# A change to a kernel

A Trainium2 kernel in Tile. Each change is traced through the code before it is run; then its result is given, and at the end why.

## The inputs

From the reference program:

~~~python
D_MODEL = 1024
BATCH = 1
SEQ = 512
DEPTH = 1
LRU_WIDTH = 1024
LRU_HEADS = 16
LRU_HEAD_DIM = LRU_WIDTH // LRU_HEADS
LRU_CONV = 4
LRU_C = 8.0
HYENA_WIDTH = 1024
HYENA_ORDER = 2
HYENA_CONV = 3
FILTER_EMB = 33
FILTER_BANDS = (FILTER_EMB - 1) // 2
FILTER_HIDDEN = 64
DECAY_FAST = 0.3
DECAY_SLOW = 1.5
DECAY_TARGET = 1e-2
N_BRANCHES = 2
IN_COLS = 2 * LRU_WIDTH + (HYENA_ORDER + 1) * HYENA_WIDTH + N_BRANCHES * D_MODEL
N_EXPERTS = 16
CAPACITY_FACTOR = 2
D_FF_EXPERT = 2 * D_MODEL
EPS = 1e-6
kernel_name = "hybrid_rglru_hyena_ecmoe_encoder"
~~~

The reference program's inputs, by name, type and shape:

~~~text
x: float32 [1, 512, 1024]
g_mix: float32 [1, 1024]
w_in: float32 [1, 1024, 7168]
conv_a_w: float32 [1, 4, 1024]
conv_a_b: float32 [1, 1024]
lru_w_r: float32 [1, 2, 16, 64, 64]
lru_b_r: float32 [1, 2, 1024]
lru_w_i: float32 [1, 2, 16, 64, 64]
lru_b_i: float32 [1, 2, 1024]
lru_lambda: float32 [1, 2, 1024]
w_a_out: float32 [1, 1024, 1024]
conv_b_w: float32 [1, 3, 3072]
conv_b_b: float32 [1, 3072]
filt_w1: float32 [1, 33, 64]
filt_b1: float32 [1, 64]
filt_w2: float32 [1, 64, 64]
filt_b2: float32 [1, 64]
filt_w3: float32 [1, 64, 4096]
filt_freq: float32 [1, 2, 64]
filt_bias: float32 [1, 2, 1024]
w_b_out: float32 [1, 1024, 1024]
w_o: float32 [1, 1024, 1024]
g_ffn: float32 [1, 1024]
w_router: float32 [1, 1024, 16]
w_gate: float32 [1, 16, 1024, 2048]
w_up: float32 [1, 16, 1024, 2048]
w_down: float32 [1, 16, 2048, 1024]
g_final: float32 [1024]
~~~

## The kernel

This version passes the check below. Parts that the changes do not touch are left out, as marked.

~~~python
import heapq
import math
from contextlib import ExitStack
import numpy as np
import concourse.bass as bass
import concourse.tile as tile
from concourse import mybir
from concourse._compat import with_exitstack
F32 = mybir.dt.float32
F32R = mybir.dt.float32r
I32 = mybir.dt.int32
AF = mybir.ActivationFunctionType
# ... lines 13 to 16 left out
S = 512
D = 1024
NE = 16
# ... lines 20 to 22 left out
KT = D // 128
CV = {}
_o = 0
for _n, _w in (("g_mix", 8), ("ca_w", 32), ("ca_b", 8), ("b_r", 16), ("b_i", 16), ("lam", 16),
               ("cb_w", 72), ("cb_b", 24), ("fbias", 16), ("g_ffn", 8)):
    CV[_n] = (_o, _w)
    _o += _w
# ... lines 30 to 56 stand in the diff
        self.t = 0
        self.n = 0
        self.q = []
    def at(self, lag, fn):
        heapq.heappush(self.q, (self.t + lag, self.n, fn))
        self.n += 1
    def tick(self):
        self.t += 1
        self.run()
    def run(self):
        while self.q and self.q[0][0] <= self.t:
            heapq.heappop(self.q)[2]()
    def flush(self):
        while self.q:
            self.tick()
def win(ap, dims, off=0):
    return bass.AP(tensor=ap.tensor, offset=ap.offset + off, ap=[list(ap.ap[0])] + [list(d) for d in dims])
@with_exitstack
def block_kernel(ctx, tc, A, out, dbg=None):
    nc = tc.nc
    V, P, T, G, SY = nc.vector, nc.scalar, nc.tensor, nc.gpsimd, nc.sync
# ... lines 78 to 80 left out
    def open_(*names):
        for nm in names:
            side, tags = POOLS[nm]
            opened[nm] = tc.alloc_tile_pool(name=nm, bufs=1, side=side, reuse_waits="tile")
            for t, n in tags.items():
                where[t] = (opened[nm], n)
    def close_(*names):
        for nm in names:
            opened.pop(nm).release()
    dram = ctx.enter_context(tc.tile_pool(name="dr", bufs=1, space=DRAM))
    cnt = [0]
    def t_(shape, dt=F32, nm="t"):
        cnt[0] += 1
        pool, n = where[nm]
        return pool.tile(shape, dt, name=f"{nm}{cnt[0]}", tag=nm, bufs=n)
    def act(out, in_, func=AF.Copy, **kw):
        P.activation(out=out, in_=in_, func=func, **kw)
    def tt(e, out, a, b, op):
        e.tensor_tensor(out=out, in0=a, in1=b, op=op)
    def stt(out, a, s, b, op0, op1):
        V.scalar_tensor_tensor(out=out, in0=a, scalar=s, in1=b, op0=op0, op1=op1)
    def f(ap):
        return ap.bitcast(F32)
    def dump(nm, ap):
        if nm in dbg:
            SY.dma_start(out=dbg[nm], in_=ap)
    df = Defer()
    psx = ExitStack()
    psp = psx.enter_context(tc.tile_pool(name="ps", bufs=8, space=PSUM))
# ... lines 110 to 116 stand in the diff
    ident = t_([128, 128], nm="ident")
    P.dma_start(out=ident, in_=A["ident"])
    cv = t_([128, NCV], nm="cv")
    P.dma_start(out=cv, in_=A["cvec"])
    fpar = t_([128, 4], nm="fpar")
    P.dma_start(out=fpar, in_=A["fpar"])
    zT = t_([33, S], nm="zT")
    P.dma_start(out=zT, in_=A["zT"])
    w1 = t_([33, 64], nm="w1")
    P.dma_start(out=w1, in_=A["fw1"])
    w2 = t_([64, 128], nm="w2")
    P.dma_start(out=w2, in_=A["fw2"])
# ... lines 129 to 131 left out
    def cvr(nm):
        o, w = CV[nm]
        return cv[:, o:o + w]
    wlist = []
    for i in range(8):
        wlist.append(("w_in", 2048 + i * 128))
    for i in range(8):
        wlist.append(("w_in", 3072 + i * 128))
    for i in range(8):
        wlist.append(("w_in", 4096 + i * 128))
# ... lines 142 to 153 stand in the diff
        i = wst["raw"]
        if i >= len(wlist):
            return
        wst["raw"] += 1
        src, c0 = wlist[i]
        r = t_([128, KT, 128], nm="wr")
        SY.dma_start(out=r, in_=A[src][:, c0:c0 + 128].rearrange("(k p) c -> p k c", p=128))
        wraw[i] = r
# ... lines 162 to 172 left out
    def proj(hi, lo):
        h, l = wsp.pop(wst["use"])
        wst["use"] += 1
        p = ps_()
        n = 0
        for a, b in ((h, hi), (l, hi), (h, lo)):
            for k in range(KT):
                T.matmul(p, lhsT=a[:, k, :], rhs=b[k], start=(n == 0), stop=(n == 23))
                n += 1
        return p
    def slot():
        w_raw()
        w_prep()
# ... lines 186 to 217 stand in the diff
        u = t_([128, n], nm="ru")
        V.tensor_scalar(m, ssq, 1.0 / D, EPS, op0=ALU.mult, op1=ALU.add)
        act(r, m, AF.Sqrt)
        V.reciprocal(out=r, in_=r)
        tt(V, u, r, r, ALU.mult)
# ... lines 223 to 233 left out
    hT2 = t_([128, 2, KT, S], F32R, nm="hT2")
    hTh = [hT2[:, 0, k, :] for k in range(KT)]
    hTl = [hT2[:, 1, k, :] for k in range(KT)]
    for k in range(KT):
        p = ps_()
        for i in range(4):
# ... lines 240 to 367 stand in the diff
        stt(o[:, 1:S], p[:, 0:S - 1], cvs("cb_w", ch), o[:, 1:S], ALU.mult, ALU.add)
        stt(o[:, 0:S - 1], p[:, 1:S], cvs("cb_w", 48 + ch), o[:, 0:S - 1], ALU.mult, ALU.add)
        return o
    eoT = {}
    def fold(z):
        eo = t_([128, 2, 256], nm="eo")
# ... lines 374 to 376 left out
    def eo_trans(n, i, eo):
        key = (n, i // 2)
        if i % 2 == 0:
            eoT[key] = (t_([128, 4, 256], F32R, nm="eoh"), t_([128, 4, 256], F32R, nm="eol"))
        hi, lo = eoT[key]
        p = ps_()
        for q in range(4):
            T.transpose(p[:, q * 128:(q + 1) * 128], eo[:, q // 2, (q % 2) * 128:(q % 2 + 1) * 128], ident)
        pv = p.rearrange("p (q c) -> p q c", q=4)
        c0 = (i % 2) * 128
# ... lines 387 to 393 stand in the diff
    Ks, Y = {}, {}
    def k_load(n, j):
        kv = kd[n, j].rearrange("p (a b) -> p a b", a=4)
# ... lines 397 to 403 stand in the diff
        hi, lo = eoT.pop((n, j))
        k = Ks.pop((n, j))
        ys = []
        for fc in range(4):
            p = ps_()
            for q in range(2):
                tab = (FC, FS)[q]
# ... lines 411 to 416 left out
            def post(p=p, fc=fc):
                pr = t_([128, 2, 512], nm="pr")
                tt(V, pr, win(p, [[0, 2], [1, 512]]), win(k[fc], [[256, 2], [1, 512]]), ALU.mult)
                y = t_([128, 2, 256], nm="y")
                tt(G, y, pr[:, :, 0:256], pr[:, :, 256:512], ALU.add)
                yh = t_([128, 512], F32R, nm="yh")
                yl = t_([128, 512], F32R, nm="yl")
                yv = y.rearrange("p a b -> p (a b)")
                act(yh, yv)
                tt(V, yl, yv, f(yh), ALU.subtract)
                ys.append((yh, yl))
            post()
        Y[n, j] = ys
    def inv(n, i):
        ys = Y[n, i // 2]
        p = ps_()
        for q in range(2):
            tab = (IC, IS)[q]
            m = 0
            for a, b in ((0, 0), (1, 0), (0, 1)):
                for fc in range(4):
                    c0 = (1 - q) * 256 + (i % 2) * 128
# ... lines 439 to 443 left out
    def inv_post(n, i, p):
        qs = t_([128, 256], nm="qs")
# ... lines 446 to 448 left out
        tt(V, y[:, 255::-1], p[:, 0:256], qs, ALU.subtract)
        stt(y, zt.pop((n, i)), cvs("fbias", n * 8 + i), y, ALU.mult, ALU.add)
        z = t_([128, S], nm="z")
        tt(G, z, y, gt.pop((n, i)), ALU.mult)
        if n == 0:
            zt[1, i] = z
# ... lines 455 to 486 stand in the diff
        df.at(1, lambda: inv_post(n, i, p))
# ... lines 488 to 559 stand in the diff
            P.dma_start(out=bd[h * 64:h * 64 + 64, :, h * 64:h * 64 + 64],
                        in_=A["lru_wg"][i, h].rearrange("p (g c) -> p g c", g=4))
        slot()
        p = proj(hTh, hTl)
        def post():
            xa = t_([128, S], nm="xa")
            act(xa, p, AF.Identity, scale=cvs("ca_w", 16 + i), bias=cvs("ca_b", i))
            stt(xa[:, 2:S], p[:, 0:S - 2], cvs("ca_w", i), xa[:, 2:S], ALU.mult, ALU.add)
            stt(xa[:, 1:S], p[:, 0:S - 1], cvs("ca_w", 8 + i), xa[:, 1:S], ALU.mult, ALU.add)
# ... lines 569 to 575 stand in the diff
        def post():
            u = t_([128, S], nm="gu")
            act(u, p, AF.Square)
            c1 = math.sqrt(2.0 / math.pi)
            V.tensor_scalar(u, u, c1 * 0.044715, c1, op0=ALU.mult, op1=ALU.add)
            tt(V, u, u, p, ALU.mult)
# ... lines 582 to 595 stand in the diff
        slot()
        p = proj(hTh, hTl)
        def post():
            t = t_([128, S], nm="tg")
# ... lines 600 to 626 stand in the diff
            r = t_([128, KT, 128], nm="wr")
            c0 = q * 256 + j * 128
            SY.dma_start(out=r, in_=A["w_o"][:, c0:c0 + 128].rearrange("(k p) c -> p k c", p=128))
# ... lines 630 to 660 stand in the diff
    P.dma_start(out=slotc, in_=A["slotc"])
    rt = t_([16, 2048], nm="rt")
    sel = rt[:, 0:1024].rearrange("e (p c) -> e p c", p=8)
    P.dma_start(out=sel, in_=A["sel"].rearrange("e (p c) -> e p c", p=8))
    gff = t_([128, D], nm="gff")
    P.dma_start(out=gff, in_=A["g_ffn_b"])
    wr = t_([128, KT, NE], nm="wrt")
    P.dma_start(out=wr, in_=A["w_router"].rearrange("(k p) e -> p k e", p=128))
    wq = []
    for pr in range(8):
# ... lines 671 to 674 left out
    wtile = {}
    wn = [0]
    def e_load(q=SY):
        i = wn[0]
        if i >= len(wq):
# ... lines 680 to 686 stand in the diff
        else:
# ... lines 688 to 707 stand in the diff
            for a, b in ((mh, 0), (mh, 1), (ml, 0)):
                for k in range(KT):
# ... lines 710 to 753 stand in the diff
        T.transpose(p[0:16, i * 128:(i + 1) * 128], aff[:, i, :], ident)
    V.tensor_copy(affT, p[0:16])
    work = t_([16, S], nm="work")
    m8 = t_([16, 8], nm="m8")
    src = affT
    for r in range(8):
        V.max(out=m8, in_=src)
        V.match_replace(out=work, in_to_replace=m8, in_values=src, imm_value=-1.0)
        src = work
    msk = t_([16, S], nm="msk")
    posm = rt[:, 1536:2048]
# ... lines 765 to 771 stand in the diff
    p = ps_()
    for i in range(4):
        T.transpose(p[:, i * 16:(i + 1) * 16], posm[:, i * 128:(i + 1) * 128], ident[0:16, 0:16])
# ... lines 775 to 782 stand in the diff
        cnt[0] += 1
        return ps2.tile(list(shape), F32, name=f"q{cnt[0]}", tag=tag, bufs=bufs)
    def gather(pr):
        pm = t_([128, 4, 128], nm="pm")
# ... lines 787 to 791 left out
        for b in range(2):
            p = p2("m", 2)
            for k in range(4):
                kk = 4 * b + k
# ... lines 796 to 803 left out
        T.matmul(pa, lhsT=sel[:, pr, :], rhs=affT, start=True, stop=True)
        T.matmul(pb, lhsT=sel[:, pr, :], rhs=posm, start=True, stop=True)
# ... lines 806 to 827 left out
    def down_part(pr, c, s, acc):
# ... lines 829 to 832 left out
        st = t_([128, 4, 128], nm="sT")
        act(st.rearrange("p j c -> p (j c)"), p)
        wa, wb = wtile.pop(("w_down", ea, c)), wtile.pop(("w_down", eb, c))
# ... lines 836 to 843 left out
    def scatter(pr, ye, sc, done=None):
# ... lines 845 to 860 left out
    for pr in range(8):
# ... lines 862 to 877 left out
    SY.dma_start(out=gfin, in_=A["g_fin_b"])
    down_part(*prev)
    ye = ye_of(prev[3])
    sf = t_([128, 4], nm="sf")
    def done(i):
        o = hh[:, i, :]
        act(o, xm[:, i, :], AF.Square, accum_out=sf[:, i:i + 1])
        r = rstd_of(sf[:, i:i + 1], 1)
# ... lines 886 to 892 stand in the diff
    L = S
    tl = np.linspace(0.0, 1.0, L, dtype=f32)
    w = (f32(2.0 * math.pi / L) * np.arange(L, dtype=f32)).astype(f32)[:, None]
    fb = np.linspace(1e-4, 15, 16, dtype=f32)[None, :]
    a = (w * fb).astype(f32)
    z = np.concatenate([tl[:, None], np.cos(a), -np.sin(a)], axis=-1).astype(f32)
    dl = np.abs(np.linspace(math.log(1e-2) / 1.5, math.log(1e-2) / 0.3, 1024, dtype=f32))
    decay = np.exp(-(tl[:, None] * dl[None, :]).astype(f32)).astype(f32)
    fr = np.arange(256)
# ... lines 902 to 913 left out
    return {
        "ident": np.eye(128, dtype=f32),
        "zT": np.ascontiguousarray(z[t].T),
        "decay": np.ascontiguousarray(decay[t]),
# ... lines 918 to 925 stand in the diff
    g = {k: np.asarray(v) for k, v in inp.items()}
    def ch(v):
        return v.reshape(-1, 128).T
    cvec = np.concatenate([ch(g["g_mix"]), ch(g["conv_a_w"]), ch(g["conv_a_b"]), ch(g["lru_b_r"]), ch(g["lru_b_i"]),
# ... lines 930 to 957 left out
~~~

## The check

Each version is built for the chip and then run in the instruction-level simulator with its race detector on. The run must end, and the outputs must be finite and agree with the reference within bounds. A version can fail by a data race, a semaphore race, a deadlock, NaN or inf, wrong values, a read of memory that it has not written, or a refusal by the build. The simulator fills memory that was never written with NaN and refuses most reads of bytes that still belong to an earlier tile. Tile gives a tile its slot at its first write; tiles of one tag take their slots in the order in which the code first writes them, while other ready work may be reordered; a deadlock over slots is found when the kernel is built.

## Change 1, to the kernel above

~~~diff
--- before.py
+++ after.py
@@ -30,27 +30,28 @@
 NCV = _o
 POOLS = {
     "base": ("left", dict(ident=1, cv=1, fpar=1, l8=1, l16=1, hb=1, quarter=1, sp=4, spi=1, ssq=1, rm=2, rr=2, ru=2,
-                          iota=1, slotc=1, ssq2=1, aff=1, mx=1, sm=1, m8=1, pT=1, sf=1)),
-    "A": ("left", dict(hT2=1, wr=4, wh=2, wl=2)),
-    "zz": ("left", dict(z=10)),
+                          iota=1, slotc=1, ssq2=1, aff=1, mx=1, sm=1, m8=1, pT=1, sf=1, wrt=1, dmy=1, gw=1, lg=1)),
+    "A": ("right", dict(hT2=1, wr=4, wh=2, wl=2)),
+    "bx": ("left", dict(bd=2, xa=2)),
+    "zz": ("left", dict(z=9, gx=4)),
     "S": ("left", dict(Sh=1, Sl=1, S0=1)),
     "F0": ("right", dict(x=4, junk=1, zT=1, w1=1, w2=1, sa=1, sk=1, s=2)),
-    "F": ("left", dict(KCh=1, KCl=1, KSh=1, KSl=1, tr=1, wf=1, wb=1, wc=2, wst=2, EDh=8, EDl=8, ed=3, bs=2, Kt=3, dec=4)),
-    "H": ("left", dict(FCh=1, FCl=1, FSh=1, FSl=1, ICh=1, ICl=1, ISh=1, ISl=1, tr=1, K=5, yh=5, yl=5, eoh=2, eol=2,
-                       pr=2, y=2, qs=2, yt=2, eo=3, gx=4)),
-    "mA": ("left", dict(mA=8, tg=4)),
+    "F": ("left", dict(dec=4, wf=1, wb=1, wc=2, wst=4, ed=3, KCh=1, KCl=1, KSh=1, KSl=1, pr=1, EDh=6, EDl=6, bs=2,
+                       kr=3, ki=2)),
+    "H": ("left", dict(FCh=1, FCl=1, FSh=1, FSl=1, ICh=1, ICl=1, ISh=1, ISl=1, K=5, yh=5, yl=5, eoh=2, eol=2,
+                       pr=2, y=2, qs=2, yt=2, eo=2)),
+    "mA": ("left", dict(mA=8, tg=7)),
     "hA": ("left", dict(hAh=8, hAl=8)),
-    "L": ("left", dict(bd=2, la=4, le=4, li=4, lh=4, xa=2, gu=3)),
-    "pers": ("right", dict(xm=1, rt=1, gff=1, wrt=1)),
+    "L": ("left", dict(la=4, le=4, li=4, lh=4, gu=3)),
     "m": ("right", dict(mh=8, ml=8)),
-    "wo0": ("right", dict(woh0=1, wol0=1)),
     "z2": ("left", dict(z2h=8, z2l=8, zr=2)),
-    "wo1": ("right", dict(wr=4, woh1=1, wol1=1, xr=1, jk=1)),
-    "we0": ("left", dict(we0=5)),
+    "pers": ("left", dict(xm=1, rt=1, gff=1)),
+    "xo": ("right", dict(xr=7)),
+    "we0": ("left", dict(we0=4)),
     "T": ("right", dict(hh=1, xe=2, pm=1, sc=2, sg=2, sT=2, ye=1)),
-    "rout": ("right", dict(hT=1, work=1, msk=1)),
+    "rout": ("right", dict(work=1, msk=1)),
     "we1": ("left", dict(we1=2)),
-    "we2": ("left", dict(we2=1)),
+    "we2": ("left", dict(we2=2)),
 }
 class Defer:
     def __init__(self):
@@ -110,7 +111,12 @@
     def ps_():
         cnt[0] += 1
         return psp.tile([128, 512], F32, name=f"ps{cnt[0]}", tag="ps")
-    open_("base", "A", "zz", "S", "F0")
+    open_("base", "A", "bx", "zz", "S", "F0")
+    dmy = t_([128, 1], nm="dmy")
+    V.memset(dmy, 1.0)
+    def preload(func):
+        act(dmy, dmy, func)
+    preload(AF.Sqrt)
     xt = [t_([128, D], nm="x") for _ in range(4)]
     for i in range(4):
         SY.dma_start(out=xt[i], in_=A["x"][i * 128:(i + 1) * 128, :])
@@ -142,12 +148,13 @@
     for i in range(8):
         wlist.append(("w_in", i * 128))
         wlist.append(("w_in", 1024 + i * 128))
-    for i in range(8):
-        wlist.append(("w_in", 5120 + i * 128))
-        wlist.append(("w_a_out", i * 128))
-    for i in range(8):
-        wlist.append(("w_in", 6144 + i * 128))
-        wlist.append(("w_b_out", i * 128))
+    for g0, wo_ in ((5120, "w_a_out"), (6144, "w_b_out")):
+        for i in range(6):
+            wlist.append(("w_in", g0 + i * 128))
+        for i in range(8):
+            wlist.append((wo_, i * 128))
+            if i < 2:
+                wlist.append(("w_in", g0 + (6 + i) * 128))
     wraw, wsp = {}, {}
     wst = {"raw": 0, "prep": 0, "use": 0}
     def w_raw():
@@ -186,32 +193,6 @@
         df.tick()
     for _ in range(4):
         w_raw()
-    def sin_of(p, b, fr, np_):
-        a = t_([np_, S], nm="sa")
-        k = t_([np_, S], nm="sk")
-        V.tensor_scalar(a, p, b, fr, op0=ALU.add, op1=ALU.mult)
-        V.tensor_scalar(k, a, float(1 / (2 * math.pi)), 12582912.0, op0=ALU.mult, op1=ALU.add)
-        V.tensor_scalar(k, k, -12582912.0, None, op0=ALU.add)
-        stt(a, k, -6.28125, a, ALU.mult, ALU.add)
-        stt(a, k, -(2 * math.pi - 6.28125), a, ALU.mult, ALU.add)
-        V.tensor_scalar(a, a, 3.1415925, -3.1415925, op0=ALU.min, op1=ALU.max)
-        s = t_([np_, S], nm="s")
-        act(s, a, AF.Sin)
-        return s
-    p = ps_()
-    T.matmul(p[0:64], lhsT=w1, rhs=zT, start=True, stop=True)
-    s1 = sin_of(p[0:64], fpar[0:64, 0:1], fpar[0:64, 2:3], 64)
-    p = ps_()
-    T.matmul(p, lhsT=w2, rhs=s1, start=True, stop=True)
-    s2 = sin_of(p, fpar[:, 1:2], fpar[:, 3:4], 128)
-    Sh = t_([128, S], F32R, nm="Sh")
-    Sl = t_([64, S], F32R, nm="Sl")
-    act(Sh, s2)
-    tt(V, Sl, s2[0:64], f(Sh)[0:64], ALU.subtract)
-    S0 = t_([64, 128], nm="S0")
-    V.memset(S0, 0.0)
-    V.tensor_scalar(S0[:, 0:1], s2[0:64, 0:1], -1.0, None, op0=ALU.mult)
-    dump("S", s2)
     def rstd_of(ssq, n):
         m = t_([128, n], nm="rm")
         r = t_([128, n], nm="rr")
@@ -240,128 +221,114 @@
             T.transpose(p[:, i * 128:(i + 1) * 128], xt[i][:, k * 128:(k + 1) * 128], ident)
         act(hTh[k], p, AF.Copy, scale=cvs("g_mix", k))
         stt(hTl[k], p, cvs("g_mix", k), f(hTh[k]), ALU.mult, ALU.subtract)
-    close_("F0")
-    open_("F")
-    def table(nm, shape, e):
-        r = t_(shape, nm="tr")
-        P.dma_start(out=r, in_=A[nm].rearrange("p (a b) -> p a b", a=shape[1]))
+    def table(nm, shape):
+        r = t_([128, 2, 512], nm="pr").rearrange("p a b -> p (a b)")
+        P.dma_start(out=r, in_=A[nm])
+        r = r.rearrange("p (a b) -> p a b", a=shape[1])
         h = t_(shape, F32R, nm=nm + "h")
         l = t_(shape, F32R, nm=nm + "l")
         act(h, r)
-        tt(e, l, r, f(h), ALU.subtract)
+        tt(G, l, r, f(h), ALU.subtract)
         return h, l
-    KC = table("KC", [128, 4, 256], V)
-    KS = table("KS", [128, 4, 256], V)
-    dec = [t_([128, D], nm="dec") for _ in range(4)]
-    for i in range(4):
-        SY.dma_start(out=dec[i], in_=A["decay"][i * 128:(i + 1) * 128, :])
-    lam = cvr("lam")
-    l8 = t_([128, 16], nm="l8")
-    l16 = t_([128, 16], nm="l16")
-    n_ = t_([128, 16], nm="sp")
-    k_ = t_([128, 16], nm="sp")
-    e_ = t_([128, 16], nm="sp")
-    q_ = t_([128, 16], nm="sp")
-    ki = t_([128, 16], I32, nm="spi")
-    V.tensor_scalar(n_, lam, -1.0, None, op0=ALU.mult)
-    tt(V, n_, n_, lam, ALU.max)
-    V.tensor_scalar(n_, n_, 86.0, None, op0=ALU.min)
-    V.tensor_scalar(k_, n_, 1.0 / math.log(2.0), 12582912.0, op0=ALU.mult, op1=ALU.add)
-    V.tensor_scalar(k_, k_, -12582912.0, None, op0=ALU.add)
-    stt(n_, k_, -0.693145751953125, n_, ALU.mult, ALU.add)
-    stt(n_, k_, -(math.log(2.0) - 0.693145751953125), n_, ALU.mult, ALU.add)
-    V.tensor_scalar(n_, n_, -1.0, None, op0=ALU.mult)
-    V.memset(e_, 1.0 / 40320.0)
-    for c in (5040.0, 720.0, 120.0, 24.0, 6.0, 2.0, 1.0, 1.0):
-        tt(V, e_, e_, n_, ALU.mult)
-        V.tensor_scalar(e_, e_, 1.0 / c, None, op0=ALU.add)
-    V.tensor_scalar(k_, k_, -8388608.0, 1065353216.0, op0=ALU.mult, op1=ALU.add)
-    V.tensor_copy(ki, k_)
-    tt(V, e_, e_, ki.bitcast(F32), ALU.mult)
-    V.tensor_scalar(q_, e_, 2.0, None, op0=ALU.add)
-    V.reciprocal(out=q_, in_=q_)
-    tt(V, e_, e_, q_, ALU.mult)
-    tt(V, q_, e_, e_, ALU.mult)
-    V.memset(k_, 2.0 / 19.0)
-    for c in (17.0, 15.0, 13.0, 11.0, 9.0, 7.0, 5.0, 3.0, 1.0):
-        tt(V, k_, k_, q_, ALU.mult)
-        V.tensor_scalar(k_, k_, 2.0 / c, None, op0=ALU.add)
-    tt(V, k_, k_, e_, ALU.mult)
-    V.tensor_scalar(n_, lam, -1.0, 0.0, op0=ALU.mult, op1=ALU.max)
-    tt(V, k_, k_, n_, ALU.add)
-    V.tensor_scalar(l8, k_, -4.0, None, op0=ALU.mult)
-    V.tensor_scalar(l16, k_, -8.0, None, op0=ALU.mult)
-    hb = t_([128, 32], nm="hb")
-    V.tensor_scalar(hb[:, 0:16], cvr("b_r"), 0.5, None, op0=ALU.mult)
-    V.tensor_scalar(hb[:, 16:32], cvr("b_i"), 0.5, None, op0=ALU.mult)
-    quarter = t_([128, 1], nm="quarter")
-    V.memset(quarter, 0.25)
+    def sin_of(p, b, fr, np_):
+        a = t_([np_, S], nm="sa")
+        k = t_([np_, S], nm="sk")
+        V.tensor_scalar(a, p, b, fr, op0=ALU.add, op1=ALU.mult)
+        V.tensor_scalar(k, a, float(1 / (2 * math.pi)), 12582912.0, op0=ALU.mult, op1=ALU.add)
+        V.tensor_scalar(k, k, -12582912.0, None, op0=ALU.add)
+        stt(a, k, -6.28125, a, ALU.mult, ALU.add)
+        stt(a, k, -(2 * math.pi - 6.28125), a, ALU.mult, ALU.add)
+        V.tensor_scalar(a, a, 3.1415925, -3.1415925, op0=ALU.min, op1=ALU.max)
+        s = t_([np_, S], nm="s")
+        act(s, a, AF.Sin)
+        return s
+    Sh = t_([128, S], F32R, nm="Sh")
+    Sl = t_([64, S], F32R, nm="Sl")
+    S0 = t_([64, 128], nm="S0")
+    s1 = []
+    def feat1():
+        p = ps_()
+        T.matmul(p[0:64], lhsT=w1, rhs=zT, start=True, stop=True)
+        s1.append(sin_of(p[0:64], fpar[0:64, 0:1], fpar[0:64, 2:3], 64))
+    def feat2():
+        p = ps_()
+        T.matmul(p, lhsT=w2, rhs=s1[0], start=True, stop=True)
+        s2 = sin_of(p, fpar[:, 1:2], fpar[:, 3:4], 128)
+        act(Sh, s2)
+        tt(V, Sl, s2[0:64], f(Sh)[0:64], ALU.subtract)
+        V.memset(S0, 0.0)
+        V.tensor_scalar(S0[:, 0:1], s2[0:64, 0:1], -1.0, None, op0=ALU.mult)
+        dump("S", s2)
     kd = dram.tile([2, 4, 128, 12 * 256], F32, name="kd")
-    def filt_a(n, hf):
+    def filt_load(n, hf):
         wf = t_([128, 512], nm="wf")
         wb = t_([128, 512], nm="wb")
+        c0 = n * 2048 + hf * 512
         for half in range(2):
             o = half * 64
-            c0 = n * 2048 + hf * 512
             SY.dma_start(out=wf[o:o + 64], in_=A["filt_w3"][:, c0:c0 + 512])
             SY.dma_start(out=wb[o:o + 64], in_=A["filt_w3"][:, c0 + 1024:c0 + 1536])
+        return wf, wb
+    def filt_prep(wf, wb):
         parts = []
         for op in (ALU.add, ALU.subtract):
             w = t_([128, 512], nm="wc")
-            tt(V, w, wb, wf, op)
+            tt(G, w, wb, wf, op)
             st = t_([128, 512], F32R, nm="wst")
             act(st, w)
             tt(V, st[64:128], w[64:128], f(st)[64:128], ALU.subtract)
             parts.append(st)
-        res = []
-        for q in range(2):
-            hi, lo = [], []
-            for c in range(4):
+        return parts
+    def filt_a(hf, q, part, wb):
+        hi, lo = [], []
+        for c in range(4):
+            p = ps_()
+            fix = q == 0 and c == 0
+            T.matmul(p, lhsT=Sh[:, c * 128:(c + 1) * 128], rhs=part, start=True, stop=False)
+            T.matmul(p, lhsT=Sl[:, c * 128:(c + 1) * 128], rhs=part[0:64], start=False, stop=not fix)
+            if fix:
+                T.matmul(p, lhsT=S0, rhs=wb[0:64], start=False, stop=True)
+            e = t_([128, 512], nm="ed")
+            tt(V, e, p, dec[c][:, hf * 512:(hf + 1) * 512], ALU.mult)
+            hi.append(t_([128, 512], F32R, nm="EDh"))
+            lo.append(t_([128, 512], F32R, nm="EDl"))
+            act(hi[c], e)
+            tt(G if c % 2 else V, lo[c], e, f(hi[c]), ALU.subtract)
+        return hi, lo
+    def filt_b(n, hf, q, res):
+        hi, lo = res
+        tab = (KC, KS)[q]
+        for fc in range(2):
+            ab = []
+            for par in range(2):
                 p = ps_()
-                fix = q == 0 and c == 0
-                T.matmul(p, lhsT=Sh[:, c * 128:(c + 1) * 128], rhs=parts[q], start=True, stop=False)
-                T.matmul(p, lhsT=Sl[:, c * 128:(c + 1) * 128], rhs=parts[q][0:64], start=False, stop=not fix)
-                if fix:
-                    T.matmul(p, lhsT=S0, rhs=wb[0:64], start=False, stop=True)
-                e = t_([128, 512], nm="ed")
-                tt(V, e, p, dec[c][:, hf * 512:(hf + 1) * 512], ALU.mult)
-                hi.append(t_([128, 512], F32R, nm="EDh"))
-                lo.append(t_([128, 512], F32R, nm="EDl"))
-                act(hi[c], e)
-                tt(G if c % 2 else V, lo[c], e, f(hi[c]), ALU.subtract)
-            res.append((hi, lo))
-        return res
-    def filt_b(n, hf, res):
-        for fc in range(2):
-            K, K2 = (t_([128, 2, 3, 256], nm="Kt") for _ in range(2))
-            for q, tab in ((0, KC), (1, KS)):
-                hi, lo = res[q]
-                ab = []
-                for par in range(2):
-                    p = ps_()
-                    m = 0
-                    for a, b in ((0, hi), (1, hi), (0, lo)):
-                        for c in (2 * par, 2 * par + 1):
-                            T.matmul(p, lhsT=tab[a][:, c, fc * 128:(fc + 1) * 128], rhs=b[c],
-                                     start=(m == 0), stop=(m == 5))
-                            m += 1
-                    ab.append(p)
+                m = 0
+                for a, b in ((0, hi), (1, hi), (0, lo)):
+                    for c in (2 * par, 2 * par + 1):
+                        T.matmul(p, lhsT=tab[a][:, c, fc * 128:(fc + 1) * 128], rhs=b[c],
+                                 start=(m == 0), stop=(m == 5))
+                        m += 1
+                ab.append(p)
+            def post(ab=ab, fc=fc):
                 bs = t_([128, 512], nm="bs")
                 act(bs, ab[1])
-                bv = bs.rearrange("p (j c) -> p j c", j=2)
-                av = ab[0].rearrange("p (j c) -> p j c", j=2)
-                if q == 0:
-                    tt(V, K[:, :, 1, :], av, bv, ALU.add)
-                    tt(V, K2[:, :, 1, :], av, bv, ALU.subtract)
-                else:
-                    tt(V, K[:, :, 2, :], av, bv, ALU.add)
-                    stt(K[:, :, 0, :], av, -1.0, bv, ALU.mult, ALU.subtract)
-                    tt(V, K2[:, :, 0, :], av, bv, ALU.subtract)
-                    stt(K2[:, :, 2, :], av, -1.0, bv, ALU.mult, ALU.add)
-            for g, kk in ((fc, K), (fc + 2, K2)):
-                for j in range(2):
-                    P.dma_start(out=kd[n, 2 * hf + j][:, g * 768:(g + 1) * 768],
-                                in_=kk[:, j].rearrange("p b c -> p (b c)"))
+                for g, ops in ((fc, ALU.add), (fc + 2, ALU.subtract)):
+                    if q == 0:
+                        k = t_([128, 512], nm="kr")
+                        tt(V, k, ab[0], bs, ops)
+                    else:
+                        k = t_([128, 2, 512], nm="ki")
+                        x, y = (1, 0) if ops == ALU.add else (0, 1)
+                        tt(V, k[:, x, :], ab[0], bs, ops)
+                        act(k[:, y, :], k[:, x, :], AF.Copy, scale=-1.0)
+                    for j in range(2):
+                        o = kd[n, 2 * hf + j]
+                        if q == 0:
+                            SY.dma_start(out=o[:, g * 768 + 256:g * 768 + 512], in_=k[:, j * 256:(j + 1) * 256])
+                        else:
+                            SY.dma_start(out=win(o, [[512, 2], [1, 256]], g * 768),
+                                         in_=k[:, :, j * 256:(j + 1) * 256])
+            df.at(1, post)
     def conv3(p, ch, nm):
         o = t_([128, S], nm=nm)
         act(o, p, AF.Identity, scale=cvs("cb_w", 24 + ch), bias=cvs("cb_b", ch))
@@ -387,7 +354,6 @@
         act(hi[:, :, c0:c0 + 128], pv)
         tt(V, lo[:, :, c0:c0 + 128], pv, f(hi)[:, :, c0:c0 + 128], ALU.subtract)
     def job_prep(n, j):
-        k_load(n, j)
         for i in (2 * j, 2 * j + 1):
             eo = fold(zt[n, i])
             df.at(2, lambda i=i, eo=eo: eo_trans(n, i, eo))
@@ -397,7 +363,7 @@
         ks = []
         for fc in range(4):
             k = t_([128, 768], nm="K")
-            P.dma_start(out=k, in_=kv[:, fc, :])
+            SY.dma_start(out=k, in_=kv[:, fc, :])
             ks.append(k)
         Ks[n, j] = ks
     def fwd(n, j):
@@ -455,32 +421,99 @@
         else:
             P.dma_start(out=z2d[i], in_=z)
     z2d = dram.tile([8, 128, S], F32, name="z2d")
-    Kt = {}
-    w_raw()
+    l8 = t_([128, 16], nm="l8")
+    l16 = t_([128, 16], nm="l16")
+    hb = t_([128, 32], nm="hb")
+    quarter = t_([128, 1], nm="quarter")
+    def decay_rates():
+        lam = cvr("lam")
+        n_ = t_([128, 16], nm="sp")
+        k_ = t_([128, 16], nm="sp")
+        e_ = t_([128, 16], nm="sp")
+        q_ = t_([128, 16], nm="sp")
+        ki = t_([128, 16], I32, nm="spi")
+        V.tensor_scalar(n_, lam, -1.0, None, op0=ALU.mult)
+        tt(V, n_, n_, lam, ALU.max)
+        V.tensor_scalar(n_, n_, 86.0, None, op0=ALU.min)
+        V.tensor_scalar(k_, n_, 1.0 / math.log(2.0), 12582912.0, op0=ALU.mult, op1=ALU.add)
+        V.tensor_scalar(k_, k_, -12582912.0, None, op0=ALU.add)
+        stt(n_, k_, -0.693145751953125, n_, ALU.mult, ALU.add)
+        stt(n_, k_, -(math.log(2.0) - 0.693145751953125), n_, ALU.mult, ALU.add)
+        V.tensor_scalar(n_, n_, -1.0, None, op0=ALU.mult)
+        V.memset(e_, 1.0 / 40320.0)
+        for c in (5040.0, 720.0, 120.0, 24.0, 6.0, 2.0, 1.0, 1.0):
+            tt(V, e_, e_, n_, ALU.mult)
+            V.tensor_scalar(e_, e_, 1.0 / c, None, op0=ALU.add)
+        V.tensor_scalar(k_, k_, -8388608.0, 1065353216.0, op0=ALU.mult, op1=ALU.add)
+        V.tensor_copy(ki, k_)
+        tt(V, e_, e_, ki.bitcast(F32), ALU.mult)
+        V.tensor_scalar(q_, e_, 2.0, None, op0=ALU.add)
+        V.reciprocal(out=q_, in_=q_)
+        tt(V, e_, e_, q_, ALU.mult)
+        tt(V, q_, e_, e_, ALU.mult)
+        V.memset(k_, 2.0 / 19.0)
+        for c in (17.0, 15.0, 13.0, 11.0, 9.0, 7.0, 5.0, 3.0, 1.0):
+            tt(V, k_, k_, q_, ALU.mult)
+            V.tensor_scalar(k_, k_, 2.0 / c, None, op0=ALU.add)
+        tt(V, k_, k_, e_, ALU.mult)
+        V.tensor_scalar(n_, lam, -1.0, 0.0, op0=ALU.mult, op1=ALU.max)
+        tt(V, k_, k_, n_, ALU.add)
+        V.tensor_scalar(l8, k_, -4.0, None, op0=ALU.mult)
+        V.tensor_scalar(l16, k_, -8.0, None, op0=ALU.mult)
+        V.tensor_scalar(hb[:, 0:16], cvr("b_r"), 0.5, None, op0=ALU.mult)
+        V.tensor_scalar(hb[:, 16:32], cvr("b_i"), 0.5, None, op0=ALU.mult)
+        V.memset(quarter, 0.25)
     w_prep()
     def v_slot(i):
         slot()
         p = proj(hTh, hTl)
         df.at(1, lambda: zt.__setitem__((0, i), conv3(p, i, "z")))
-    jobs = [(0, 0), (0, 1), (1, 0), (1, 1)]
-    vi = 0
-    for n, hf in jobs:
-        res = filt_a(n, hf)
-        v_slot(vi)
-        vi += 1
-        filt_b(n, hf, res)
-        v_slot(vi)
-        vi += 1
-    close_("F", "S")
-    open_("H")
-    FC = table("FC", [128, 2, 512], V)
-    FS = table("FS", [128, 2, 512], V)
-    IC = table("IC", [128, 4, 256], V)
-    IS = table("IS", [128, 4, 256], V)
     def x_slot(n, i):
         slot()
         p = proj(hTh, hTl)
         df.at(1, lambda: gt.__setitem__((n, i), conv3(p, 8 * (n + 1) + i, "gx")))
+    feat1()
+    v_slot(0)
+    feat2()
+    close_("F0")
+    open_("F")
+    dec = [t_([128, D], nm="dec") for _ in range(4)]
+    jobs = [(0, 0), (0, 1), (1, 0), (1, 1)]
+    wfb = [filt_load(*jobs[0])]
+    for i in range(4):
+        SY.dma_start(out=dec[i], in_=A["decay"][i * 128:(i + 1) * 128, :])
+    v_slot(1)
+    parts = filt_prep(*wfb[0])
+    KC = table("KC", [128, 4, 256])
+    v_slot(2)
+    KS = table("KS", [128, 4, 256])
+    decay_rates()
+    fill = [lambda i=i: v_slot(i) for i in range(3, 8)] + [lambda i=i: x_slot(0, i) for i in range(2)]
+    for q, (n, hf) in enumerate(jobs):
+        res = filt_a(hf, 0, parts[0], wfb[q][1])
+        if q < 3:
+            wfb.append(filt_load(*jobs[q + 1]))
+        if fill:
+            fill.pop(0)()
+        else:
+            df.tick()
+        filt_b(n, hf, 0, res)
+        df.tick()
+        res = filt_a(hf, 1, parts[1], None)
+        if q < 3:
+            parts = filt_prep(*wfb[q + 1])
+        if fill:
+            fill.pop(0)()
+        else:
+            df.tick()
+        filt_b(n, hf, 1, res)
+        df.tick()
+    df.tick()
+    df.tick()
+    close_("F", "S")
+    open_("H")
+    FC = table("FC", [128, 2, 512])
+    FS = table("FS", [128, 2, 512])
     def inv_slot(n, i):
         df.tick()
         p = inv(n, i)
@@ -488,72 +521,12 @@
     def fwd_slot(n, j):
         df.tick()
         fwd(n, j)
-    cjobs = [(n, j) for n in range(2) for j in range(4)]
-    job_prep(0, 0)
-    x_slot(0, 0)
-    x_slot(0, 1)
-    for q, (n, j) in enumerate(cjobs):
-        fwd_slot(n, j)
-        if q + 1 < 8:
-            job_prep(*cjobs[q + 1])
-            nn, nj = cjobs[q + 1]
-            x_slot(nn, 2 * nj)
-            x_slot(nn, 2 * nj + 1)
-        inv_slot(n, 2 * j)
-        inv_slot(n, 2 * j + 1)
-    df.tick()
-    close_("H", "zz")
-    open_("mA", "hA", "L")
     bds = []
     for b in range(2):
         bd = t_([128, 4, 128], nm="bd")
         G.memset(bd, 0.0)
         bds.append(bd)
-    hAh = [t_([128, S], F32R, nm="hAh") for _ in range(KT)]
-    hAl = [t_([128, S], F32R, nm="hAl") for _ in range(KT)]
-    def lru_gates(i, xa):
-        bd = bds[i % 2]
-        res = {}
-        for d in range(2):
-            for g in range(2):
-                p = ps_()
-                T.matmul(p, lhsT=bd[:, 2 * d + g, :], rhs=xa, start=True, stop=True)
-                res[d, g] = p
-        st = {}
-        for d in range(2):
-            a = t_([128, S], nm="la")
-            e2 = t_([128, S], nm="le")
-            ti = t_([128, S], nm="li")
-            act(e2, res[d, 0], AF.Tanh, scale=0.5, bias=hb[:, d * 8 + i:d * 8 + i + 1])
-            act(ti, res[d, 1], AF.Tanh, scale=0.5, bias=hb[:, 16 + d * 8 + i:16 + d * 8 + i + 1])
-            c4 = l8[:, d * 8 + i:d * 8 + i + 1]
-            c8 = l16[:, d * 8 + i:d * 8 + i + 1]
-            act(a, e2, AF.Exp, scale=c4, bias=c4)
-            act(e2, e2, AF.Exp, scale=c8, bias=c8)
-            V.tensor_scalar(e2, e2, 1.0, None, op0=ALU.min)
-            stt(ti, ti, 1.0, xa, ALU.add, ALU.mult)
-            st[d] = (a, e2, ti)
-        return st
-    def lru_scan(i, st, gl):
-        hs = []
-        for d in range(2):
-            a, e2, ti = st[d]
-            act(e2, e2, AF.Sqrt, scale=-0.25, bias=quarter)
-        for d in range(2):
-            a, e2, ti = st[d]
-            c = 0 if d == 0 else S - 1
-            G.memset(e2[:, c:c + 1], 0.5)
-            tt(G, ti, ti, e2, ALU.mult)
-            h = t_([128, S], nm="lh")
-            if d == 0:
-                V.tensor_tensor_scan(h, a, ti, 0.0, op0=ALU.mult, op1=ALU.add)
-            else:
-                V.tensor_tensor_scan(h[:, ::-1], a[:, ::-1], ti[:, ::-1], 0.0, op0=ALU.mult, op1=ALU.add)
-            hs.append(h)
-        tt(G, hs[0], hs[0], hs[1], ALU.add)
-        stt(hs[0], hs[0], 0.5, gl, ALU.mult, ALU.mult)
-        act(hAh[i], hs[0])
-        tt(V, hAl[i], hs[0], f(hAh[i]), ALU.subtract)
+    xas, gls, lst = {}, {}, {}
     def ax_slot(i):
         bd = bds[i % 2]
         for h in range(2):
@@ -569,7 +542,86 @@
             stt(xa[:, 0:S - 1], p[:, 1:S], cvs("ca_w", 24 + i), xa[:, 0:S - 1], ALU.mult, ALU.add)
             xas[i] = xa
         df.at(1, post)
-    xas, gls = {}, {}
+    cjobs = [(n, j) for n in range(2) for j in range(4)]
+    job_prep(0, 0)
+    k_load(0, 0)
+    df.tick()
+    IC = table("IC", [128, 4, 256])
+    df.tick()
+    IS = table("IS", [128, 4, 256])
+    df.tick()
+    for q, (n, j) in enumerate(cjobs):
+        if q + 1 < 8:
+            job_prep(*cjobs[q + 1])
+        fwd_slot(n, j)
+        if q + 1 < 8:
+            k_load(*cjobs[q + 1])
+            nn, nj = cjobs[q + 1]
+            x_slot(nn, 2 * nj)
+            x_slot(nn, 2 * nj + 1)
+        else:
+            ax_slot(0)
+        inv_slot(n, 2 * j)
+        inv_slot(n, 2 * j + 1)
+    df.tick()
+    df.tick()
+    close_("H", "zz")
+    open_("mA", "hA", "L")
+    hAh = [t_([128, S], F32R, nm="hAh") for _ in range(KT)]
+    hAl = [t_([128, S], F32R, nm="hAl") for _ in range(KT)]
+    def lru_gates(i):
+        xa = xas.pop(i)
+        bd = bds[i % 2]
+        res = {}
+        for d in range(2):
+            for g in range(2):
+                p = ps_()
+                T.matmul(p, lhsT=bd[:, 2 * d + g, :], rhs=xa, start=True, stop=True)
+                res[d, g] = p
+        def post():
+            st = []
+            for d in range(2):
+                e2 = t_([128, S], nm="le")
+                ti = t_([128, S], nm="li")
+                act(e2, res[d, 0], AF.Tanh, scale=0.5, bias=hb[:, d * 8 + i:d * 8 + i + 1])
+                act(ti, res[d, 1], AF.Tanh, scale=0.5, bias=hb[:, 16 + d * 8 + i:16 + d * 8 + i + 1])
+                stt(ti, ti, 1.0, xa, ALU.add, ALU.mult)
+                st.append((e2, ti))
+            for d in range(2):
+                e2, ti = st[d]
+                a = t_([128, S], nm="la")
+                c4 = l8[:, d * 8 + i:d * 8 + i + 1]
+                c8 = l16[:, d * 8 + i:d * 8 + i + 1]
+                act(a, e2, AF.Exp, scale=c4, bias=c4)
+                act(e2, e2, AF.Exp, scale=c8, bias=c8)
+                V.tensor_scalar(e2, e2, 1.0, None, op0=ALU.min)
+                st[d] = (a, e2, ti)
+            df.at(1, lambda: lru_mult(i, st))
+        df.at(1, post)
+    def lru_mult(i, st):
+        for d in range(2):
+            a, e2, ti = st[d]
+            act(e2, e2, AF.Sqrt, scale=-0.25, bias=quarter)
+            c = 0 if d == 0 else S - 1
+            G.memset(e2[:, c:c + 1], 0.5)
+            tt(G, ti, ti, e2, ALU.mult)
+        df.at(1, lambda: lru_scan(i, st))
+    def lru_scan(i, st):
+        hs = []
+        for d in range(2):
+            a, e2, ti = st[d]
+            h = t_([128, S], nm="lh")
+            if d == 0:
+                V.tensor_tensor_scan(h, a, ti, 0.0, op0=ALU.mult, op1=ALU.add)
+            else:
+                V.tensor_tensor_scan(h[:, ::-1], a[:, ::-1], ti[:, ::-1], 0.0, op0=ALU.mult, op1=ALU.add)
+            hs.append(h)
+        tt(G, hs[0], hs[0], hs[1], ALU.add)
+        df.at(1, lambda: lru_out(i, hs[0]))
+    def lru_out(i, h):
+        stt(h, h, 0.5, gls.pop(i), ALU.mult, ALU.mult)
+        act(hAh[i], h)
+        tt(V, hAl[i], h, f(hAh[i]), ALU.subtract)
     def ag_slot(i):
         slot()
         p = proj(hTh, hTl)
@@ -582,14 +634,12 @@
             act(u, u, AF.Tanh)
             stt(u, u, 1.0, p, ALU.add, ALU.mult)
             gls[i] = u
-            st = lru_gates(i, xas.pop(i))
-            df.at(1, lambda: lru_scan(i, st, gls.pop(i)))
+        lru_gates(i)
         df.at(1, post)
     for i in range(8):
-        ax_slot(i)
+        if i:
+            ax_slot(i)
         ag_slot(i)
-    df.flush()
-    close_("L")
     mA = [t_([128, S], nm="mA") for _ in range(KT)]
     tg = {}
     def gate_slot(key):
@@ -600,27 +650,52 @@
             act(t, p, AF.Tanh, scale=0.5)
             tg[key] = t
         df.at(1, post)
-    for i in range(8):
-        gate_slot(("A", i))
-        slot()
-        p = proj(hAh, hAl)
-        df.at(1, lambda i=i, p=p: stt(mA[i], tg.pop(("A", i)), 1.0, p, ALU.add, ALU.mult))
+    def branch(key, rhs, post):
+        for i in range(6):
+            gate_slot((key, i))
+        h, l = rhs()
+        for i in range(8):
+            slot()
+            p = proj(h, l)
+            df.at(1, lambda i=i, p=p: post(i, p))
+            if i < 2:
+                gate_slot((key, 6 + i))
+    def post_a(i, p):
+        stt(mA[i], tg.pop(("A", i)), 1.0, p, ALU.add, ALU.mult)
+    def rhs_a():
+        df.run()
+        return hAh, hAl
+    branch("A", rhs_a, post_a)
     df.flush()
-    close_("hA")
-    open_("pers", "m", "wo0", "z2")
-    z2h, z2l = [], []
-    for i in range(8):
-        z = t_([128, S], nm="zr")
-        P.dma_start(out=z, in_=z2d[i])
-        h = t_([128, S], F32R, nm="z2h")
-        l = t_([128, S], F32R, nm="z2l")
-        act(h, z)
-        tt(V, l, z, f(h), ALU.subtract)
-        z2h.append(h)
-        z2l.append(l)
+    close_("L", "hA")
+    open_("z2", "m")
+    z2h, z2l = [None] * 8, [None] * 8
     mh = [t_([128, S], F32R, nm="mh") for _ in range(KT)]
     ml = [t_([128, S], F32R, nm="ml") for _ in range(KT)]
-    wor = {}
+    def z2_load(i):
+        z = t_([128, S], nm="zr")
+        SY.dma_start(out=z, in_=z2d[i])
+        def post():
+            h = t_([128, S], F32R, nm="z2h")
+            l = t_([128, S], F32R, nm="z2l")
+            act(h, z)
+            tt(V, l, z, f(h), ALU.subtract)
+            z2h[i], z2l[i] = h, l
+        df.at(2, post)
+    def post_b(i, p):
+        t = tg.pop(("B", i))
+        stt(t, t, 1.0, p, ALU.add, ALU.mult)
+        tt(V, t, t, mA[i], ALU.add)
+        act(mh[i], t, AF.Copy, scale=0.5)
+        stt(ml[i], t, 0.5, f(mh[i]), ALU.mult, ALU.subtract)
+    for i in range(6):
+        gate_slot(("B", i))
+        z2_load(i)
+        if i >= 4:
+            z2_load(2 + i)
+    df.tick()
+    df.tick()
+    wor, wo = {}, {}
     def wo_load(q):
         rs_ = []
         for j in range(2):
@@ -630,31 +705,29 @@
             rs_.append(r)
         wor[q] = rs_
     def wo_prep(q):
-        h = t_([128, KT, 256], F32R, nm=f"woh{q % 2}")
-        l = t_([128, KT, 256], F32R, nm=f"wol{q % 2}")
+        v = hT2[:, q % 2].rearrange("p k c -> p (k c)").rearrange("p (a k c) -> p a k c", a=2, k=KT)
+        h, l = v[:, 0], v[:, 1]
         for j, r in enumerate(wor.pop(q)):
             c = slice(j * 128, (j + 1) * 128)
             act(h[:, :, c], r)
             tt(V if j else G, l[:, :, c], r, f(h)[:, :, c], ALU.subtract)
-        return h, l
+        wo[q] = h, l
     for i in range(8):
-        gate_slot(("B", i))
         slot()
         p = proj(z2h, z2l)
-        def post(i=i, p=p):
-            t = tg.pop(("B", i))
-            stt(t, t, 1.0, p, ALU.add, ALU.mult)
-            tt(V, t, t, mA[i], ALU.add)
-            act(mh[i], t, AF.Copy, scale=0.5)
-            stt(ml[i], t, 0.5, f(mh[i]), ALU.mult, ALU.subtract)
-        df.at(1, post)
+        df.at(1, lambda i=i, p=p: post_b(i, p))
+        if i < 2:
+            gate_slot(("B", 6 + i))
+        if i in (4, 5):
+            wo_load(i - 4)
+        if i == 6:
+            wo_prep(0)
+        if i == 7:
+            wo_prep(1)
+    df.flush()
+    close_("z2", "mA", "bx")
+    open_("pers", "we0", "xo")
     xm = t_([128, 4, D], nm="xm")
-    wo_load(0)
-    wo = {0: wo_prep(0)}
-    df.flush()
-    close_("z2", "mA", "A")
-    open_("wo1", "we0")
-    wo_load(1)
     iota64 = t_([128, 64], nm="iota")
     P.dma_start(out=iota64, in_=A["iota64"])
     slotc = t_([128, 1], nm="slotc")
@@ -680,7 +753,7 @@
             return
         wn[0] += 1
         nm, e, c = wq[i]
-        tag = "we0" if i % 8 < 5 else "we1" if i % 8 < 7 else "we2"
+        tag = "we0" if i % 8 < 4 else "we1" if i % 8 < 6 else "we2"
         if nm == "w_down":
             t = t_([128, 4, 1024], nm=tag)
             q.dma_start(out=t, in_=A[nm][e, c * 512:(c + 1) * 512, :].rearrange("(k p) d -> p k d", p=128))
@@ -688,20 +761,43 @@
             t = t_([128, KT, 512], nm=tag)
             q.dma_start(out=t, in_=A[nm][e, :, c * 512:(c + 1) * 512].rearrange("(k p) f -> p k f", p=128))
         wtile[nm, e, c] = t
-    for _ in range(3):
+    for _ in range(4):
         e_load(P)
+    gw = t_([128, KT, NE], nm="gw")
+    tt(V, gw, wr, win(cv, [[1, KT], [0, NE]], CV["g_ffn"][0]), ALU.mult)
     ssq2 = t_([128, 4, 4], nm="ssq2")
-    jk = t_([128, 256], nm="jk")
+    lg = t_([128, 64], nm="lg")
+    plv = lg.rearrange("p (i e) -> p i e", i=4)
+    def logits_of(q):
+        x2 = t_([128, KT, 128], nm="wr").rearrange("p k c -> p (k c)").rearrange("p (a c) -> p a c", a=2)
+        for k in (2 * q, 2 * q + 1):
+            p = ps_()
+            for i in range(4):
+                T.transpose(p[:, i * 128:(i + 1) * 128], xm[:, i, k * 128:(k + 1) * 128], ident)
+            xT = x2[:, k % 2, :]
+            if k % 2:
+                act(xT, p)
+            else:
+                V.tensor_copy(xT, p)
+        p = ps_()
+        for i in range(4):
+            for a in range(2):
+                T.matmul(p[:, i * 16:(i + 1) * 16], lhsT=x2[:, a, i * 128:(i + 1) * 128], rhs=gw[:, 2 * q + a, :],
+                         start=(a == 0), stop=(a == 1))
+        if q == 0:
+            V.tensor_copy(lg, p[:, 0:64])
+        else:
+            tt(V, lg, lg, p[:, 0:64], ALU.add)
+    preload(AF.Sqrt)
     for q in range(4):
-        if q < 3:
-            wo[q + 1] = wo_prep(q + 1)
         if q < 2:
             wo_load(q + 2)
-            e_load(P)
         w = wo.pop(q)
         cs = slice(q * 256, (q + 1) * 256)
-        xr = t_([128, 4, 256], nm="xr")
-        P.dma_start(out=xr, in_=A["x"][:, cs].rearrange("(i p) d -> p i d", p=128))
+        xrs = []
+        for i in range(4):
+            xrs.append(t_([128, 256], nm="xr"))
+            SY.dma_start(out=xrs[i], in_=A["x"][i * 128:(i + 1) * 128, cs])
         for i in range(4):
             p = ps_()[:, 0:256]
             n = 0
@@ -710,44 +806,35 @@
                     T.matmul(p, lhsT=a[k][:, i * 128:(i + 1) * 128], rhs=w[b][:, k, :],
                              start=(n == 0), stop=(n == 23))
                     n += 1
-            tt(V, xm[:, i, cs], p, xr[:, i, :], ALU.add)
-            act(jk, xm[:, i, cs], AF.Square, accum_out=ssq2[:, q, i:i + 1])
+            tt(V, xm[:, i, cs], p, xrs[i], ALU.add)
+            act(xrs[i], xm[:, i, cs], AF.Square, accum_out=ssq2[:, q, i:i + 1])
+            if i == 1 and q > 0:
+                logits_of(q - 1)
+        if q < 2:
+            wo_prep(q + 2)
+    logits_of(3)
     dump("xm", xm)
-    close_("wo1", "wo0", "m")
-    open_("T", "rout", "we1")
-    for _ in range(2):
-        e_load(P)
     for q in range(1, 4):
         tt(V, ssq2[:, 0, :], ssq2[:, 0, :], ssq2[:, q, :], ALU.add)
     rs2 = rstd_of(ssq2[:, 0, :], 4)
-    hh = t_([128, 4, D], nm="hh")
-    for i in range(4):
-        stt(hh[:, i, :], xm[:, i, :], rs2[:, i:i + 1], gff, ALU.mult, ALU.mult)
-    hT = t_([128, KT, S], nm="hT")
-    for k in range(KT):
-        p = ps_()
-        for i in range(4):
-            T.transpose(p[:, i * 128:(i + 1) * 128], hh[:, i, k * 128:(k + 1) * 128], ident)
-        if k % 2:
-            act(hT[:, k, :], p)
-        else:
-            V.tensor_copy(hT[:, k, :], p)
+    preload(AF.Exp)
+    close_("xo", "m", "A")
+    open_("T", "rout")
     aff = t_([128, 4, NE], nm="aff")
-    pl = ps_()
-    plv = pl[:, 0:64].rearrange("p (i e) -> p i e", i=4)
-    for i in range(4):
-        for k in range(KT):
-            T.matmul(plv[:, i, :], lhsT=hT[:, k, i * 128:(i + 1) * 128], rhs=wr[:, k, :],
-                     start=(k == 0), stop=(k == KT - 1))
     mx = t_([128, 4], nm="mx")
     V.tensor_reduce(out=mx, in_=plv, axis=AX.X, op=ALU.max)
-    V.tensor_scalar(mx, mx, -1.0, None, op0=ALU.mult)
+    stt(mx, mx, -1.0, rs2, ALU.mult, ALU.mult)
     sm = t_([128, 4], nm="sm")
     for i in range(4):
-        act(aff[:, i, :], plv[:, i, :], AF.Exp, bias=mx[:, i:i + 1], accum_out=sm[:, i:i + 1])
+        act(aff[:, i, :], plv[:, i, :], AF.Exp, scale=rs2[:, i:i + 1], bias=mx[:, i:i + 1],
+            accum_out=sm[:, i:i + 1])
     V.reciprocal(out=sm, in_=sm)
     for i in range(4):
         V.tensor_scalar(aff[:, i, :], aff[:, i, :], sm[:, i:i + 1], None, op0=ALU.mult)
+    hh = t_([128, 4, D], nm="hh")
+    for i in range(4):
+        act(hh[:, i, :], xm[:, i, :], AF.Copy, scale=rs2[:, i:i + 1])
+        tt(G, hh[:, i, :], hh[:, i, :], gff, ALU.mult)
     affT = rt[:, 1024:1536]
     p = ps_()
     for i in range(4):
@@ -765,7 +852,6 @@
     V.tensor_scalar(msk, work, 0.0, None, op0=ALU.is_lt)
     V.tensor_tensor_scan(posm, msk, msk, 0.0, op0=ALU.add, op1=ALU.max)
     tt(V, posm, posm, msk, ALU.mult)
-    V.tensor_scalar(posm, posm, -1.0, None, op0=ALU.add)
     dump("affT", affT)
     dump("posm", posm)
     pT = t_([128, 4, NE], nm="pT")
@@ -775,8 +861,9 @@
     V.tensor_copy(pT.rearrange("p i e -> p (i e)"), p[:, 0:64])
     psx.close()
     close_("rout")
-    open_("we2")
-    e_load(P)
+    open_("we1", "we2")
+    for _ in range(4):
+        e_load(P)
     ps2 = ctx.enter_context(tc.tile_pool(name="ps2", bufs=1, space=PSUM))
     gx = ExitStack()
     def p2(tag, bufs, shape=(128, 512)):
@@ -886,7 +973,7 @@
         stt(o, xm[:, i, :], r, gfin, ALU.mult, ALU.mult)
         SY.dma_start(out=out[i * 128:(i + 1) * 128, :], in_=o)
     scatter(7, ye, sc, done)
-    close_("we2", "we1", "we0", "base", "T", "pers")
+    close_("we2", "we1", "we0", "pers", "base", "T")
 def _tables():
     t = np.concatenate([np.arange(0, S, 2), np.arange(1, S, 2)])
     f32 = np.float32
@@ -918,8 +1005,8 @@
         "KC": pack(np.cos(ang), 4), "KS": pack(np.sin(ang), 4),
         "FC": pack(np.cos(af), 2), "FS": pack(np.sin(af), 2),
         "IC": pack(np.cos(af).T / 512, 4), "IS": pack(np.sin(af).T / 512, 4),
-        "iota64": np.ascontiguousarray(np.broadcast_to(np.arange(64, dtype=f32), (128, 64))),
-        "slotc": np.ascontiguousarray((np.arange(128) % 64).astype(f32)[:, None]),
+        "iota64": np.ascontiguousarray(np.broadcast_to(np.arange(1, 65, dtype=f32), (128, 64))),
+        "slotc": np.ascontiguousarray((np.arange(128) % 64 + 1).astype(f32)[:, None]),
         "sel": sel.reshape(16, -1),
     }
 def _arrays(inp):
~~~

### Trace

1. Hunks in order.
   - POOLS: `A` moves to the right side, `bx` and `xo` are new, `z=9, gx=4` share `zz`, and the `F`, `H`, `mA`, `pers` and `we*` tags change.
   - `dmy`/`preload` are added, and `wlist` is reordered for the gates.
   - The sine code becomes `feat1`/`feat2`; `table` stages through tag `pr`.
   - The filter is split into `filt_load/prep/a/b`, with tiles `kr`, `ki` and SY writes to `kd`.
   - `k_load` leaves `job_prep`; the decay rates become a function.
   - The LRU becomes a deferred chain; gates run six ahead (`tg=7`); `z2_load` is deferred.
   - `wo_prep` stores into `hT2`; the router uses `gw`, `lg`, `logits_of`.
   - `posm` loses its `-1`; `iota64` and `slotc` gain 1. Expert weights are tagged 4/2/2.

2. Pool order.
   - Left: base, bx, zz, S, then F. `close_("F","S")`, H, `close_("H","zz")`, mA, hA, L, `close_("L","hA")`, z2, `close_("z2","mA","bx")`, pers, we0, we1, we2.
   - Right: A, F0 out, m, xo, `close_("xo","m","A")`, T, rout out.
   - Every release is last-in first-out on its side.

3. Does phase F fit? KiB: A 32+16+8+8=64, bx 8, zz 18+8=26, S 4.5.
   - F is dec 16, wf 2, wb 2, wc 4, wst 8, ed 6, K tables 16, pr 4, ED 24, bs 4, kr 6, ki 8 = 100.
   - That is 202.5 KiB, 207,360 bytes. Base, with 32-byte padding, is about 4,544 (cv 864, ident, wrt and gw 512 each, lg 256, the rest small). Sum 211,904.
   - The Trainium skill gives about 208 KiB usable, 212,992. It fits.

4. Does phase H fit? Tables 32, K 15, yh and yl 20, eoh and eol 16, pr 8, y 4, qs 2, yt 4, eo 4 = 105.
   - With A, bx, zz: 203 KiB = 207,872, plus 4,544 = 212,416. It fits by about 400 bytes.
   - Tag `w2` has no printed pool; its allocation is untouched. 212,416 is tight, but inside.

5. Filter values. Formerly K held [-(a+b), A+B, a+b] and K2 [a-b, A-B, -(a-b)].
   - Now for ADD, `x, y = (1, 0)`: `k[:,1]`=a+b, `k[:,0]` its negative. `win(o, [[512, 2], [1, 256]], g * 768)` sends index 0 to column 0 and index 1 to 512. For SUB index 0 holds a-b. The q=0 tile goes to 256..511. All three blocks match.
   - Each `tt(V, k, ab[0], bs, ops)` has one PSUM input, as the Trainium skill requires of VectorE.

6. Can filter slots block? `filt_a` first-writes four EDh of 6; `filt_b` has emitted its reads before the next `filt_a`. The next `filt_load` overwrites the one `wb` slot only after the S0 matmul is emitted, and `wf` after `filt_prep`. `filt_b` holds four banks plus one projection, then `df.tick()` runs both posts: 5 of 8. The two ticks before `close_("F","S")` leave no pending post.

7. Convolution loop. `job_prep(0,0)` schedules transposes at lag 2; three ticks precede `fwd(0,0)`.
   - At q=0 `job_prep(0,1)` takes both `eo` slots; they are transposed at the second tick, and five ticks pass before the next prep.
   - At q=3 it needs `zt[1,0]`, made by q=0's `inv_post`. At q=6, `zt[1,6]` and `zt[1,7]` come from q=3's slots, by q=4's tick.
   - Eight z live plus one: `zt.pop` is read before the ninth is written. gx holds four at most. K holds four of 5, since `k_load` follows `fwd`.

8. Weight order. Uses run v 8, x 16, then ax0, ag0, ax1 and so on; `ax_slot(0)` sits at q=7 after all x slots. In `branch`: gates 0..5, proj 0, gate 6, proj 1, gate 7, proj 2... `wlist` appends the same sequence, for B too.

9. LRU chain. For i: `lru_gates(i)` runs after `slot()` has ticked, so `xas[i]` exists.
   - Its post runs at ax(i+1)'s tick, `lru_mult` at ag(i+1), `lru_scan` at ax(i+2), `lru_out` at ag(i+2). `gls[i]` was set at the first of these.
   - At ax(i+2), scan(i) was pushed before post(i+1), so in the written order `la` peaks at 2. `bd[i%2]` is rewritten after `lru_gates(i-2)`.
   - For i=7 the four steps finish within the six gate slots, before `rhs_a`. PSUM: p plus four gates plus one, 6 of 8.

10. `tg=7`: six are live when `post_a(0)` pops the first; gate 6 then adds one. It never exceeds seven.

11. `z2_load` with `zr=2`: at i=4 tiles 3, 4, 6 are wanted. Could tile 6 block its own release? It waits on `post(3)`, which depends on no later SY load. Later loads are written 4, 6, 5, 7, and the posts run in that same order. After two ticks all `z2h` exist. No cycle.

12. `wo_prep` over `hT2`: last gate read of `hTh/hTl` is at i=1; `wo_prep(0)` is at i=6, through views of the same tile, so the accesses are ordered. The 4096 columns split as 2x8x256.
   - `wr`: at i=5 the last tile of `wo_load(1)` waits for weight 7's `w_prep`, in slot 6. That closes. `wo_prep(2)` overwrites half 0 after q=0's matmuls.

13. Router. `gw[p,k,e]` = W·g_ffn with `cv` chunk k matching `"(k p) e -> p k e"`. `logits_of(q-1)` comes after all four i of q-1.
   - Each 16-column group finishes its two matmuls before the next start; the Trainium skill says clearing touches bits, not data. `lg` is copied at q=0 before any add.
   - Softmax uses scale `rs2` and bias `-max*rs2`, with positive `rs2`: the same logits up to rounding. `hh` is rebuilt as xm·rs2·gff.

14. Positions: unselected is now 0, selected 1..64; `iota64` is 1..64 and `slotc` 1..64. `sel` carries either form linearly. The compares are left out; both sides shift by one.

15. Expert tags: 4+2+2 equals the eight-load period; loads 4..7 come after `open_("we1", "we2")`. The weight total stays 128 KiB, and base grows under 1 KiB beside T.

16. Weighing: no fault followed from any step. The riskiest access is the reuse of `hT2` for output weights, closed by `wo_prep(0)` at i=6 writing views of the tracked tile. The thinnest margin is phase H. A pass is forecast.

Verdict before the run: it passes the check (chance of passing: 77 in 100).

### Result

The version passed the check.

## Why change 1 passed

A near version deadlocked:

~~~text
DeadlockException: Deadlock detected!
Tile wr402_1631 (needed by I-1632, InstDMACopy from kernel.py::167) is waiting for a slot of tag 'wr' of pool 'A' (bufs=4); all of that tag's slots are held by wr237_999, wr272_1128, wr303_1252, wr394_1584.
Tile K370_1490 (needed by I-1491, InstDMACopy from kernel.py::367) is waiting for a slot of tag 'K' of pool 'H' (bufs=5); all of that tag's slots are held by K353_1446, K354_1448, K355_1450, K368_1486, K369_1488.
If the tiles on a line above must be live at the same time, raise bufs= for their tag or give some of them another tag.
  line 1035, in kernel: with tile.TileContext(nc) as tc:
~~~

From that version to this one (the hunks that bear on the fault; 5 others are left out):

~~~diff
--- before.py
+++ after.py
@@ -355,5 +355,4 @@
         tt(V, lo[:, :, c0:c0 + 128], pv, f(hi)[:, :, c0:c0 + 128], ALU.subtract)
     def job_prep(n, j):
-        k_load(n, j)
         for i in (2 * j, 2 * j + 1):
             eo = fold(zt[n, i])
@@ -365,5 +364,5 @@
         for fc in range(4):
             k = t_([128, 768], nm="K")
-            P.dma_start(out=k, in_=kv[:, fc, :])
+            SY.dma_start(out=k, in_=kv[:, fc, :])
             ks.append(k)
         Ks[n, j] = ks
@@ -546,4 +545,5 @@
     cjobs = [(n, j) for n in range(2) for j in range(4)]
     job_prep(0, 0)
+    k_load(0, 0)
     df.tick()
     IC = table("IC", [128, 4, 256])
@@ -556,4 +556,5 @@
         fwd_slot(n, j)
         if q + 1 < 8:
+            k_load(*cjobs[q + 1])
             nn, nj = cjobs[q + 1]
             x_slot(nn, 2 * nj)
~~~

The likeliest place to break was the `K` tag: five slots, four tiles per job. This change calls `job_prep(*cjobs[q + 1])` before `fwd_slot(n, j)`. The old kernel called it after, which protected its `k_load` inside `job_prep`. Here `k_load` is separate, stands after `fwd_slot`, and issues on `SY`.

The near version kept `k_load` in `job_prep`, on `P`, ahead of `fwd`. Counting names from K355 (two `eo`, two tables, one `eo_trans` pair) makes K368 the first tile of job (0,1), so the stop is at q=0. Two of its tiles got slots; K370 waits while K353 to K355 still await `fwd(0, 0)`. That forward pass needs `act(yh, yv)`, emitted later on the same ScalarE queue, which `tc.manual_schedule()` keeps in written order. V's `yl` subtract waits for `yh` and likely keeps fc=1's multiply from reading K353. wr402, the second x slot's load, is likely stuck behind the same queue, through the split in `w_prep`, whose lines are left out.

The deciding rule, from the code and message: a load waiting for a slot must not stand, on an in-order queue, before work that frees the slot. Which of move and queue change suffices alone was not run.

On a chip. No chip run of this version is shown, and a pass in the simulator leaves that open.

The trace in hindsight. The forecast was right. Step 7 touched the deciding line, "since `k_load` follows `fwd`", but only as a slot count: it never asked which queue carries the load or what stands behind it. Step 16 instead named the reuse of `hT2` as riskiest.

Step 4 is false in "Tag `w2` has no printed pool": the `F0` entry of `POOLS` lists `w2=1`, and `F0` is closed before `H` opens, so its 512 bytes do not count there. Step 7 is false in "three ticks precede `fwd(0,0)`": three explicit ticks plus the one in `fwd_slot` make four. Step 15 is false in "base grows under 1 KiB": wrt 512, dmy 32, gw 512 and lg 256 add 1,312 bytes.

Step 12's wait on `w_prep` and step 14's compares rested on left-out lines. The pass settles the thin space margin of step 4 and those two doubts for the simulator.

To carry over. When a prefetch is moved ahead of the work that frees its slots, check which engine's queue issues the load and whether the freeing work needs a later instruction on that same queue.
